# Vector engine's mask construction moved later in the input-projection loop, with the π/2 constant split off

A Trainium2 kernel in raw Bass, reviewed for correctness before it was run.

## The reference

~~~python
import math
import jax, jax.numpy as jnp
from jax import lax
import numpy as np
D_MODEL = 2048
BATCH = 1
SEQ = 256
DEPTH = 1
BW = D_MODEL // 4
N_BRANCH = 3
HG_HEADS = 4
HG_DIM = BW // HG_HEADS
HG_CHUNK = 16
S5_GROUP = 16
S5_GROUPS = BW // S5_GROUP
S5_STATE = 64
DT_MIN = 0.001
DT_MAX = 0.1
SB_HEADS = 4
SB_DIM = BW // SB_HEADS
SB_BLOCK = 128
D_FF = 256 * ((8 * D_MODEL // 3 + 255) // 256)
CONV_W = 3
EPS = 1e-6
IN_COLS = 8 * BW + N_BRANCH * D_MODEL
kernel_name = "hybrid_hgrn2_s5_stickbreak_block"
def rms_norm(x, g):
    xf = x.astype(jnp.float32)
    y = xf * lax.rsqrt(jnp.mean(xf * xf, axis=-1, keepdims=True) + EPS)
    return (y * g.astype(jnp.float32)).astype(x.dtype)
def hgrn2_mixer(q, f_logit, i_in, g, lb, norm_g):
    f32 = jnp.float32
    B_, L_, _ = q.shape
    nc = L_ // HG_CHUNK
    lb = lb.astype(f32)
    logf = jnp.logaddexp(jnp.log(lb), jnp.log1p(-lb) + jax.nn.log_sigmoid(f_logit.astype(f32)))
    k = -jnp.expm1(logf)
    def to_chunks(t):
        return t.astype(f32).reshape(B_, nc, HG_CHUNK, HG_HEADS, HG_DIM).transpose(1, 0, 3, 2, 4)
    qc, kc, vc, lfc = to_chunks(q), to_chunks(k), to_chunks(i_in), to_chunks(logf)
    causal = jnp.tril(jnp.ones((HG_CHUNK, HG_CHUNK), dtype=bool))
    def step(S, inp):
        qb, kb, vb, lfb = inp
        b = jnp.cumsum(lfb, axis=2)
        diff = b[:, :, :, None, :] - b[:, :, None, :, :]
        decay = jnp.exp(jnp.where(causal[:, :, None], diff, -jnp.inf))
        scores = jnp.einsum('bhtd,bhsd,bhtsd->bhts', qb, kb, decay)
        o = scores @ vb + jnp.einsum('bhtd,bhde->bhte', qb * jnp.exp(b), S)
        b_last = b[:, :, -1:, :]
        S_new = jnp.exp(b_last[:, :, 0, :, None]) * S + jnp.einsum(
            'bhsd,bhse->bhde', kb * jnp.exp(b_last - b), vb)
        return S_new, o
    S0 = jnp.zeros((B_, HG_HEADS, HG_DIM, HG_DIM), f32)
    _, o = lax.scan(step, S0, (qc, kc, vc, lfc))
    o = o.transpose(1, 0, 3, 2, 4).reshape(B_, L_, HG_HEADS, HG_DIM)
    o = o * lax.rsqrt(jnp.mean(o * o, axis=-1, keepdims=True) + EPS)
    o = o.reshape(B_, L_, BW) * norm_g.astype(f32) * jax.nn.silu(g.astype(f32))
    return o.astype(q.dtype)
def s5_mixer(u, a_re, a_im, b_re, b_im, c_re, c_im, d_skip, log_dt, w_glu):
    f32 = jnp.float32
    B_, L_, _ = u.shape
    uf = u.astype(f32)
    ug = uf.reshape(B_, L_, S5_GROUPS, S5_GROUP)
    dt = jnp.exp(log_dt.astype(f32))[:, None]
    lr, li = a_re.astype(f32), a_im.astype(f32)
    mag = jnp.exp(lr * dt)
    ab_re, ab_im = mag * jnp.cos(li * dt), mag * jnp.sin(li * dt)
    den = lr * lr + li * li
    nr, ni = ab_re - 1.0, ab_im
    z_re = (nr * lr + ni * li) / den
    z_im = (ni * lr - nr * li) / den
    br, bi = b_re.astype(f32), b_im.astype(f32)
    bb_re = z_re[..., None] * br - z_im[..., None] * bi
    bb_im = z_re[..., None] * bi + z_im[..., None] * br
    bu_re = jnp.einsum('gnc,blgc->blgn', bb_re, ug)
    bu_im = jnp.einsum('gnc,blgc->blgn', bb_im, ug)
    a_sc_re = jnp.broadcast_to(ab_re, bu_re.shape)
    a_sc_im = jnp.broadcast_to(ab_im, bu_im.shape)
    def combine(e1, e2):
        a1r, a1i, b1r, b1i = e1
        a2r, a2i, b2r, b2i = e2
        return (a2r * a1r - a2i * a1i, a2r * a1i + a2i * a1r,
                a2r * b1r - a2i * b1i + b2r, a2r * b1i + a2i * b1r + b2i)
    _, _, xs_re, xs_im = lax.associative_scan(combine, (a_sc_re, a_sc_im, bu_re, bu_im), axis=1)
    y = (jnp.einsum('gcn,blgn->blgc', c_re.astype(f32), xs_re)
         - jnp.einsum('gcn,blgn->blgc', c_im.astype(f32), xs_im))
    y = y.reshape(B_, L_, BW) + d_skip.astype(f32) * uf
    a = jax.nn.gelu(y)
    hg = a @ w_glu.astype(f32)
    out = hg[..., :BW] * jax.nn.sigmoid(hg[..., BW:])
    return out.astype(u.dtype)
def stick_breaking_mixer(q, k, v, q_g, k_g):
    f32 = jnp.float32
    B_, L_, _ = q.shape
    def heads(t):
        return t.astype(f32).reshape(B_, L_, SB_HEADS, SB_DIM).transpose(0, 2, 1, 3)
    qh = rms_norm(heads(q), q_g)
    kh = rms_norm(heads(k), k_g)
    vh = heads(v)
    nb = L_ // SB_BLOCK
    scale = SB_DIM ** -0.5
    outs = []
    for i in range(nb):
        n = i + 1
        qb = qh[:, :, i * SB_BLOCK:(i + 1) * SB_BLOCK]
        kb = kh[:, :, :n * SB_BLOCK].reshape(B_, SB_HEADS, n, SB_BLOCK, SB_DIM)
        vb = vh[:, :, :n * SB_BLOCK].reshape(B_, SB_HEADS, n, SB_BLOCK, SB_DIM)
        q_pos = i * SB_BLOCK + jnp.arange(SB_BLOCK)
        k_pos = jnp.arange(n * SB_BLOCK).reshape(n, SB_BLOCK)
        mask = k_pos[None] < q_pos[:, None, None]
        z = jnp.einsum('bhqd,bhnkd->bhqnk', qb, kb) * scale
        log_keep = jnp.where(mask, jax.nn.log_sigmoid(-z), 0.0)
        within = lax.cumsum(log_keep, axis=4, reverse=True) - log_keep
        blk_tot = jnp.sum(log_keep, axis=4)
        later = lax.cumsum(blk_tot, axis=3, reverse=True) - blk_tot
        w = jnp.where(mask, jnp.exp(jax.nn.log_sigmoid(z) + within + later[..., None]), 0.0)
        outs.append(jnp.einsum('bhqnk,bhnkd->bhqd', w, vb))
    o = jnp.concatenate(outs, axis=2)
    o = o.transpose(0, 2, 1, 3).reshape(B_, L_, BW)
    return o.astype(q.dtype)
def causal_depthwise_conv(u, w):
    return lax.conv_general_dilated(
        u, w[:, None, :].astype(u.dtype), window_strides=(1,), padding=[(CONV_W - 1, 0)],
        dimension_numbers=('NWC', 'WIO', 'NWC'), feature_group_count=u.shape[-1])
def setup_inputs(seed: int = 0) -> dict:
    key = jax.random.key(seed)
    ks = jax.random.split(key, 24)
    f32 = jnp.float32
    nrm = lambda k, shape, s: jax.random.normal(k, shape, f32) * s
    gain = lambda k, shape: 1.0 + 0.02 * jax.random.normal(k, shape, f32)
    return {
        "x": nrm(ks[0], (BATCH, SEQ, D_MODEL), 1.0),
        "w_in": nrm(ks[1], (DEPTH, D_MODEL, IN_COLS), D_MODEL ** -0.5),
        "norm_mix_g": gain(ks[2], (DEPTH, D_MODEL)),
        "hg_lb_logits": nrm(ks[3], (DEPTH, BW), 0.1),
        "hg_norm_g": gain(ks[4], (DEPTH, BW)),
        "s5_a_re": -0.5 + nrm(ks[5], (DEPTH, S5_GROUPS, S5_STATE), 0.01),
        "s5_a_im": math.pi * jnp.arange(S5_STATE, dtype=f32) + nrm(ks[6], (DEPTH, S5_GROUPS, S5_STATE), 0.01),
        "s5_b_re": nrm(ks[7], (DEPTH, S5_GROUPS, S5_STATE, S5_GROUP), (2 * S5_GROUP) ** -0.5),
        "s5_b_im": nrm(ks[8], (DEPTH, S5_GROUPS, S5_STATE, S5_GROUP), (2 * S5_GROUP) ** -0.5),
        "s5_c_re": nrm(ks[9], (DEPTH, S5_GROUPS, S5_GROUP, S5_STATE), (2 * S5_STATE) ** -0.5),
        "s5_c_im": nrm(ks[10], (DEPTH, S5_GROUPS, S5_GROUP, S5_STATE), (2 * S5_STATE) ** -0.5),
        "s5_d": nrm(ks[11], (DEPTH, BW), 1.0),
        "s5_log_dt": jax.random.uniform(ks[12], (DEPTH, S5_GROUPS), f32, math.log(DT_MIN), math.log(DT_MAX)),
        "s5_w_glu": nrm(ks[13], (DEPTH, BW, 2 * BW), BW ** -0.5),
        "sb_q_g": gain(ks[14], (DEPTH, SB_DIM)),
        "sb_k_g": gain(ks[15], (DEPTH, SB_DIM)),
        "w_branch": nrm(ks[16], (DEPTH, N_BRANCH, BW, D_MODEL), BW ** -0.5),
        "w_out": nrm(ks[17], (DEPTH, D_MODEL, D_MODEL), D_MODEL ** -0.5),
        "norm_ffn_g": gain(ks[18], (DEPTH, D_MODEL)),
        "w_up": nrm(ks[19], (DEPTH, D_MODEL, 2 * D_FF), D_MODEL ** -0.5),
        "conv_w": nrm(ks[20], (DEPTH, CONV_W, 2 * D_FF), CONV_W ** -0.5),
        "w_down": nrm(ks[21], (DEPTH, D_FF, D_MODEL), D_FF ** -0.5),
    }
def reference(x, w_in, norm_mix_g, hg_lb_logits, hg_norm_g, s5_a_re, s5_a_im, s5_b_re, s5_b_im,
              s5_c_re, s5_c_im, s5_d, s5_log_dt, s5_w_glu, sb_q_g, sb_k_g, w_branch, w_out,
              norm_ffn_g, w_up, conv_w, w_down):
    lb_all = jnp.cumsum(jax.nn.softmax(hg_lb_logits.astype(jnp.float32), axis=0), axis=0)
    lb_all = lb_all - lb_all[0:1]
    split_at = [BW * i for i in range(1, 9)]
    for l in range(DEPTH):
        h = rms_norm(x, norm_mix_g[l])
        proj = h @ w_in[l]
        hq, hf, hi, hg, su, sq, sk, sv, gates = jnp.split(proj, split_at, axis=-1)
        o_a = hgrn2_mixer(hq, hf, hi, hg, lb_all[l], hg_norm_g[l])
        o_b = s5_mixer(su, s5_a_re[l], s5_a_im[l], s5_b_re[l], s5_b_im[l], s5_c_re[l], s5_c_im[l],
                       s5_d[l], s5_log_dt[l], s5_w_glu[l])
        o_c = stick_breaking_mixer(sq, sk, sv, sb_q_g[l], sb_k_g[l])
        gate = jax.nn.sigmoid(gates)
        merged = (gate[..., :D_MODEL] * (o_a @ w_branch[l, 0])
                  + gate[..., D_MODEL:2 * D_MODEL] * (o_b @ w_branch[l, 1])
                  + gate[..., 2 * D_MODEL:] * (o_c @ w_branch[l, 2]))
        x = x + merged @ w_out[l]
        hf2 = rms_norm(x, norm_ffn_g[l])
        up = causal_depthwise_conv(hf2 @ w_up[l], conv_w[l])
        x = x + (jax.nn.silu(up[..., :D_FF]) * up[..., D_FF:]) @ w_down[l]
    return x
_drawn_inputs = setup_inputs
def setup_inputs(seed=0):
    import zlib
    import numpy as np
    out = dict(_drawn_inputs(seed))
    spreads = {}
    factors = {'norm_mix_g': 3.145,
     'hg_norm_g': 8.0,
     's5_a_re': 64.0,
     's5_a_im': 45.656,
     's5_b_re': 64.0,
     's5_b_im': 63.28,
     's5_c_re': 63.4,
     's5_c_im': 64.0,
     's5_log_dt': 46.64,
     'sb_q_g': 24.622,
     'sb_k_g': 26.676,
     'norm_ffn_g': 11.202}
    for name, (base, spread) in spreads.items():
        noise = np.random.default_rng([zlib.crc32(name.encode()), seed]).standard_normal(out[name].shape)
        drawn = base * np.exp(spread * noise) if base else spread * noise
        out[name] = __import__('jax').numpy.asarray(drawn.astype(out[name].dtype))
    for name, factor in factors.items():
        out[name] = (out[name] * factor).astype(out[name].dtype)
    return out
~~~

## The kernel before

This version passed the check below.

Parts that the change does not touch are left out, as marked.

~~~python
import math
from contextlib import ExitStack
import concourse.bass as bass
from concourse import mybir
F32 = mybir.dt.float32
F32R = mybir.dt.float32r
I32 = mybir.dt.int32
U8 = mybir.dt.uint8
ALU = mybir.AluOpType
ACT = mybir.ActivationFunctionType
P = 128
D_MODEL = 2048
SEQ = 256
BW = D_MODEL // 4
HEADS = BW // P
D_FF = 256 * ((8 * D_MODEL // 3 + 255) // 256)
KT = D_MODEL // P
FT = D_FF // P
CT = BW // P
N_BRANCH = 3
S5_GROUPS, S5_STATE, S5_CH = 32, 64, 16
ST = S5_GROUPS * S5_STATE // P
EPS = 1e-6
LEVELS = 8
HG_F, HG_Q, HG_I, HG_G, S5_U, SB_Q, SB_K, SB_V = range(8)
RING = 4
PIECE = 8
BANKS = 4
DOWN_PIECES = [PIECE] * (FT // PIECE) + [FT % PIECE]
IN_TILES = 8 * CT + N_BRANCH * KT
GLU_TILES = 2 * CT
BR_TILES = N_BRANCH * KT
OUT_TILES = KT
UP_TILES = 2 * FT
DOWN_TILES = KT
GLU_T = IN_TILES
BR_T = GLU_T + GLU_TILES
OUT_T = BR_T + BR_TILES
UP_T = OUT_T + OUT_TILES
DOWN_T = UP_T + UP_TILES
GLU_P = 2 * IN_TILES
BR_P = GLU_P + GLU_TILES // 2
OUT_P = BR_P + 2 * KT
UP_P = OUT_P + 2 * OUT_TILES
DOWN_P = UP_P + 2 * UP_TILES
assert all(x % RING == 0 for x in (GLU_P, BR_P, OUT_P, UP_P, DOWN_P, GLU_T, BR_T, OUT_T, UP_T, DOWN_T))
PRODUCTS = (["norm1", "s5_bT"] + ["lev0", "lev1", "hg_vT"] + [f"lev{k}" for k in range(2, LEVELS + 1)]
            + ["hg_o", "hg_ss", "q_ss", "k_ss", "sb_vT", "z0", "z1", "within0", "within1", "sb_o"]
            + ["bu0", "bu1", "bu2", "s5_y0", "bu3", "bu4", "s5_y1", "bu5", "bu6", "s5_y2", "bu7", "s5_y3", "norm2"])
M = {name: m for m, name in enumerate(PRODUCTS)}
AT = {"norm1": 6, "s5_bT": 8, "hg_vT": 14, "hg_o": 29, "hg_ss": 30, "q_ss": 34, "k_ss": 34, "sb_vT": 35,
# ... lines 52 to 55 left out
TABLE_AT = [42, 47, 54, 60]
HEAD_ORDER = [("x", 0), ("w", 0), ("x", 1), ("w", 1), ("x", 2), ("x", 3), ("w", 2), ("w", 3)]
MAGIC = 12582912.0
LN2 = math.log(2.0)
LN2_HI = 0.693359375
COARSE = 3072.0
TWO_PI = 6.283185307179586
TWO_PI_HI = 6.28125
BELOW_PI = 3.1415925
def layer(nc, xT, w_in, w_glu, w_br, w_out, w_up, w_down, norm_mix, norm_ffn, hg_gain, s5_small, s5_b, s5_c,
          s5_skip, sb_gain, conv, out):
    ctx = ExitStack()
    with ctx:
        def sb(name, shape, dt=F32, scope=None):
            return (scope or ctx).enter_context(nc.sbuf_tensor(name, shape, dt))
# ... lines 71 to 83 left out
        skip_s5 = sb("skip_s5", [P, CT])
        half_pi = sb("half_pi", [P, 1])
        taps = sb("taps", [P, UP_TILES, 3])
        rstd = sb("rstd", [P, SEQ])
# ... lines 88 to 128 left out
        T = [tmp[:, i, :] for i in range(7)]
        T4 = [t.rearrange("p (c t) -> p c t", c=4) for t in T]
        T2 = [tmp[:, i, :].rearrange("p (s t) -> p s t", t=P) for i in range(7)]
        bank = [ctx.enter_context(nc.psum_tensor(f"bank{b}", [P, 512], F32)) for b in range(BANKS)]
        pair = [ctx.enter_context(nc.psum_tensor(f"pair{b}", [P, 1024], F32)) for b in range(2)]
# ... lines 134 to 136 left out
        def S(name):
            if name not in sems:
                sems[name] = ctx.enter_context(nc.semaphore(name))
# ... lines 140 to 145 left out
        counts = {}
        def link(eng, ins, name):
            counts[name] = counts.get(name, 0) + 1
            ins.then_inc(S(name), 1)
# ... lines 150 to 198 left out
        def _(pe):
# ... lines 200 to 228 left out
            def level(k):
# ... lines 230 to 234 left out
                else:
                    pe.wait_ge(S("hg_factors"), 2 * k)
                    W = T4[4 + k % 2]
# ... lines 238 to 396 left out
        HG_FF, HG_QQ, HG_II, HG_GG, UU, SQ, SK = (group(g) for g in (HG_F, HG_Q, HG_I, HG_G, S5_U, SB_Q, SB_K))
        Z = tmp[:, 0:2, :].rearrange("p a b -> p (a b)")[:, 0:1536]
        LOG1P = tmp[:, 2:4, :].rearrange("p a b -> p (a b)")[:, 0:1536]
        SOFTP = tmp[:, 4:6, :].rearrange("p a b -> p (a b)")[:, 0:1536]
# ... lines 401 to 409 left out
        SIDX = {n: i for i, n in enumerate(("dt", "mag", "theta", "turns", "turns_lo", "r", "cos", "sin", "t1", "t2", "t3", "zr", "zi"))}
# ... lines 411 to 413 left out
        def _(act_e):
# ... lines 415 to 425 left out
            def run(name, out_, in_, func, **kw):
                link(act_e, act_e.activation(out_, in_, func, **kw), name)
            def rough_root(name, y, v):
                act_e.wait_ge(S(name + "_var"), 1)
# ... lines 430 to 435 left out
            def mixers(n):
                if n == 4:
                    act_e.wait_ge(S("s5_r"), 1)
                    run("s5_sin", s5v("sin"), s5v("r"), ACT.Sin)
                    run("s5_absr", s5v("t2"), s5v("r"), ACT.Abs)
                    run("s5_cos", s5v("cos"), s5v("t2"), ACT.Sin, scale=-1.0, bias=half_pi[:, 0:1])
                    c_im = s5_cT[:, 1, :, :, :].rearrange("p s a c -> p (s a c)")
                    run("s5_cT_signed", c_im, c_im, ACT.Copy, scale=-1.0)
# ... lines 444 to 458 left out
                for k in range(1, LEVELS + 1):
                    if n == AT[f"lev{k}"]:
# ... lines 461 to 467 left out
                        W = halves(T4[4 + k % 2], 2 ** (k - 1))
# ... lines 469 to 508 left out
                for g in range(4):
                    if n == TABLE_AT[g] + 3:
# ... lines 511 to 513 left out
                        run("s5_table", flat(cos), flat(cos), ACT.Abs)
                        run("s5_table", flat(cos), flat(cos), ACT.Sin, scale=-6.283185, bias=half_pi[:, 0:1])
                if n == 74:
                    act_e.wait_ge(S("s5_y"), CT)
# ... lines 518 to 563 left out
                    glu_split(m - 1)
            glu_split(CT - 1)
            def merged_hi(u, j):
                act_e.wait_ge(S("merged"), u + 1)
                act_e.activation(a_in[:, u, 0, :], merged[:, j % 2, :], ACT.Copy).then_inc(S("merged_hi"), 1)
            def branches(i, last):
                for j in range(RING):
                    for b in range(3):
                        if b:
                            if last and j >= 2:
                                hi(0, RING, OUT_P + 2 * (j - 2) + b - 1)
                            else:
                                hi(i, 2 * RING, BR_P + 2 * (j + 2) + b - 1, PIECE if b == 1 else CT)
                        n = i * (3 * RING) + (BR_T + 3 * j + b)
                        done, value = ((S("br_first"), i * RING + (j + 1)) if b == 0 else
                                       (piece_used, i * (2 * RING) + (BR_P + 2 * j + b)))
                        copy_half(n, 3 * j + b, done, value)
                    if not (isinstance(i, int) and i == 0 and j == 0):
                        merged_hi(i * RING + (j - 1), j - 1)
            branches(0, False)
            with act_e.Fori(1, KT // RING - 1) as i:
                branches(i, False)
            branches(KT // RING - 1, True)
            merged_hi(KT - 1, KT - 1)
            def outs(i, last):
                for j in range(BANKS):
                    for c in range(2):
                        if last and j >= 2:
                            hi(0, RING, UP_P + 2 * (j - 2) + c)
                        else:
                            hi(i, 2 * BANKS, OUT_P + 2 * (j + 2) + c)
                    copy_half(i * BANKS + (OUT_T + j), j, piece_used, i * (2 * BANKS) + (OUT_P + 2 * j + 2))
                    act_e.wait_ge(S("x1_ready"), i * BANKS + (j + 1))
                    t = i * BANKS + j
                    act_e.activation(h2[:, t, 0, :], x1[:, t, :], ACT.Copy, scale=gain_ffn[:, bass.ds(t, 1)]).then_inc(S("h2_hi"), 1)
            with act_e.Fori(0, OUT_TILES // BANKS - 1) as i:
                outs(i, False)
            outs(OUT_TILES // BANKS - 1, True)
            def tap2(t, j):
                act_e.wait_ge(S("up_scaled"), t + 1)
                if not (isinstance(t, int) and t < 4):
                    act_e.wait_ge(S("act_lo"), (t - 2) // 2 if isinstance(t, int) else conv_base(t, j))
                act_e.activation(convd[:, j % 4, :], padded[:, j % 2, 2:], ACT.Copy, scale=taps[:, t, 2:3]).then_inc(S("tap2"), 1)
            def ups(i, last):
                for j in range(BANKS):
                    first = isinstance(i, int) and i == 0
                    t = i * BANKS + j
                    if j % 2 == 1 and not (first and j < 3):
                        q = i * 2 + (j - 3) // 2
                        act_e.wait_ge(S("conv_done"), t - 1)
                        act_e.activation(silu[:, :], convd[:, (j - 3) % 4, :], ACT.Silu).then_inc(S("silu_done"), 1)
                    for c in range(2):
                        if last and j >= 2:
                            hi(0, RING, DOWN_P + 2 * (j - 2) + c)
                        else:
                            hi(i, 2 * BANKS, UP_P + 2 * (j + 2) + c)
                    if first and j == 1:
                        rough_root("norm2", root[:, :], var[:, :])
                    copy_half(i * BANKS + (UP_T + j), j, piece_used, i * (2 * BANKS) + (UP_P + 2 * j + 2))
                    if not (first and j == 0):
                        tap2_at(i, j - 1)
                    if j % 2 == 1 and not (first and j < 3):
                        hidden_hi(q, j)
            def tap2_at(i, j):
                t = i * BANKS + j
                act_e.wait_ge(S("up_scaled"), t + 1)
                if not (isinstance(i, int) and t < 4):
                    act_e.wait_ge(S("act_lo"), i * 2 + (j // 2 - 1))
                act_e.activation(convd[:, j % 4, :], padded[:, j % 2, 2:], ACT.Copy, scale=taps[:, t, 2:3]).then_inc(S("tap2"), 1)
            def hidden_hi(q, j):
                act_e.wait_ge(S("hidden"), q + 1)
                act_e.activation(act[:, q, 0, :], convd[:, (j - 2) % 4, :], ACT.Copy).then_inc(S("act_hi"), 1)
            ups(0, False)
            with act_e.Fori(1, UP_TILES // BANKS - 1) as i:
                ups(i, False)
            ups(UP_TILES // BANKS - 1, True)
            tap2_at(UP_TILES // BANKS, -1)
            act_e.wait_ge(S("conv_done"), UP_TILES)
            act_e.activation(silu[:, :], convd[:, 2, :], ACT.Silu).then_inc(S("silu_done"), 1)
            hidden_hi(FT - 1, 1)
            def downs(i, last):
                n_p = len(DOWN_PIECES)
                for j in range(BANKS):
                    for c in range(n_p):
                        p = j * n_p + RING + c
                        if not last or p < BANKS * n_p:
                            hi(i, BANKS * n_p, DOWN_P + p, DOWN_PIECES[p % n_p])
                    copy_half(i * BANKS + (DOWN_T + j), j, piece_used, i * (BANKS * n_p) + (DOWN_P + n_p * (j + 1)))
            with act_e.Fori(0, DOWN_TILES // BANKS - 1) as i:
                downs(i, False)
            downs(DOWN_TILES // BANKS - 1, True)
        @block.vector
        def _(ve):
            def lo(i, per, p0, blocks=PIECE):
                p, s = i * per + p0, p0 % RING
                ve.wait_ge(hi_ready, p + 1)
                w = slice(0, blocks * P)
                ve.tensor_tensor(w_lo[s][:, w], raw[s][:, w], w_hi[s][:, w].bitcast(F32), ALU.subtract).then_inc(lo_ready, 1)
            def add_halves(n, j, dest):
                ve.wait_ge(half_copied, n + 1)
                ve.tensor_tensor(dest, bank[j % BANKS][:, 0:SEQ], half[j % 2][:, :], ALU.add).then_inc(tile_summed, 1)
            def tt(name, out_, a, b, op):
                link(ve, ve.tensor_tensor(out_, a, b, op), name)
            def ts(name, out_, a, s1, s2, op0, op1=None):
                ins = ve.tensor_scalar(out_, a, s1, None, op0) if op1 is None else ve.tensor_scalar(out_, a, s1, s2, op0, op1)
                link(ve, ins, name)
            def stt(name, out_, a, s_, b, op0, op1):
                link(ve, ve.scalar_tensor_tensor(out_, a, s_, b, op0, op1), name)
            def inverse_root(name, v, y, t):
                ve.wait_ge(S(name + "_root"), 2)
                tt(name + "_newton", t, y, y, ALU.mult)
                stt(name + "_newton", t, t, -0.5, v, ALU.mult, ALU.mult)
                stt(name + "_rstd", y, t, 1.5, y, ALU.add, ALU.mult)
            def token_norm(name):
                ve.wait_ge(S(name + "_root"), 2)
                tt(name + "_newton", rstd[:, :], root[:, :], root[:, :], ALU.mult)
                stt(name + "_newton", rstd[:, :], rstd[:, :], -0.5, var[:, :], ALU.mult, ALU.mult)
                stt(name + "_rstd", rstd[:, :], rstd[:, :], 1.5, root[:, :], ALU.add, ALU.mult)
            def mean(name, out_, of):
                wait_product(ve, name)
                n_feat = D_MODEL if name.startswith("norm") else P
                taken(ve.tensor_scalar(out_, product(name)[:, 0:of], 1.0 / n_feat, EPS, ALU.mult, ALU.add), name)
                wait_taken(ve, name)
            def exact_exp(out_, x):
                c, n_, r, p = "s5_setup", s5v("t1"), s5v("t2"), s5v("t3")
                ts(c, n_, x, 1.0 / LN2, MAGIC, ALU.mult, ALU.add)
                ts(c, n_, n_, MAGIC, None, ALU.subtract)
                stt(c, r, n_, -LN2_HI, x, ALU.mult, ALU.add)
                stt(c, r, n_, -(LN2 - LN2_HI), r, ALU.mult, ALU.add)
                ts(c, p, r, 1.0 / math.factorial(8), None, ALU.mult)
                for d in range(7, 0, -1):
                    stt(c, p, p, 1.0 / math.factorial(d), r, ALU.add, ALU.mult)
                bits = s5v("r").bitcast(I32)
                ts(c, n_, n_, -126.0, 127.0, ALU.max, ALU.min)
                ts(c, bits, n_, 127.0, None, ALU.add)
                ts(c, bits, bits, 23, None, ALU.logical_shift_left)
                stt(c, out_, p, 1.0, s5v("r"), ALU.add, ALU.mult)
            def s5_decay(part):
                if part == 0:
                    ve.wait_ge(S("s5_landed"), 16 * 11)
                    exact_exp(s5v("dt"), s5_in[:, 2, :])
                    tt("s5_setup", s5v("zr"), s5_in[:, 0, :], s5v("dt"), ALU.mult)
                else:
                    exact_exp(s5v("mag"), s5v("zr"))
            def s5_angle():
                c, li = "s5_setup", s5_in[:, 1, :]
                tt(c, s5v("theta"), li, s5v("dt"), ALU.mult)
                ts(c, s5v("t3"), s5v("theta"), 1.0 / TWO_PI, MAGIC, ALU.mult, ALU.add)
                ts(c, s5v("t3"), s5v("t3"), MAGIC, None, ALU.subtract)
                stt(c, s5v("theta"), s5v("t3"), -TWO_PI_HI, s5v("theta"), ALU.mult, ALU.add)
                stt(c, s5v("theta"), s5v("t3"), -(TWO_PI - TWO_PI_HI), s5v("theta"), ALU.mult, ALU.add)
                ts(c, s5v("turns"), s5v("theta"), 1.0 / TWO_PI, None, ALU.mult)
                ts(c, s5v("turns_lo"), s5v("turns"), COARSE, COARSE, ALU.add, ALU.subtract)
                tt(c, s5v("t3"), s5v("turns"), s5v("turns_lo"), ALU.subtract)
                ts(c, s5v("turns"), s5v("turns_lo"), 0.0, None, ALU.add)
                ts(c, s5v("turns_lo"), s5v("t3"), 0.0, None, ALU.add)
                ts("s5_r", s5v("r"), s5v("theta"), BELOW_PI, -BELOW_PI, ALU.min, ALU.max)
            def s5_input_gain():
                c, lr, li = "s5_setup", s5_in[:, 0, :], s5_in[:, 1, :]
                ve.wait_ge(S("s5_cos"), 1)
                tt(c, s5v("cos"), s5v("cos"), s5v("mag"), ALU.mult)
                ts(c, s5v("cos"), s5v("cos"), 1.0, None, ALU.subtract)
                tt(c, s5v("sin"), s5v("sin"), s5v("mag"), ALU.mult)
                tt(c, s5v("t1"), lr, lr, ALU.mult)
                tt(c, s5v("t2"), li, li, ALU.mult)
                tt(c, s5v("t1"), s5v("t1"), s5v("t2"), ALU.add)
                link(ve, ve.reciprocal(s5v("t3"), s5v("t1")), c)
                tt(c, s5v("t1"), s5v("cos"), lr, ALU.mult)
                tt(c, s5v("t2"), s5v("sin"), li, ALU.mult)
                tt(c, s5v("t1"), s5v("t1"), s5v("t2"), ALU.add)
                tt(c, s5v("zr"), s5v("t1"), s5v("t3"), ALU.mult)
                tt(c, s5v("t1"), s5v("sin"), lr, ALU.mult)
                tt(c, s5v("t2"), s5v("cos"), li, ALU.mult)
                tt(c, s5v("t1"), s5v("t1"), s5v("t2"), ALU.subtract)
                tt(c, s5v("zi"), s5v("t1"), s5v("t3"), ALU.mult)
            def s5_input_weights(r):
                c = "s5_setup"
                b = T[0].rearrange("p (r s c) -> p r s c", r=4, c=S5_CH)
                full = [P, ST, S5_CH]
                zr, zi = (bc(s5v(x).unsqueeze(2), full) for x in ("zr", "zi"))
                out_ = T[1].rearrange("p (r s g c) -> p r s g c", r=2, s=ST, g=2)
                tt(c, b[:, 2], b[:, r], zr, ALU.mult)
                tt(c, b[:, 3], b[:, 1 - r], zi, ALU.mult)
                for g in range(2):
                    rows = slice(64 * g, 64 * g + 64)
                    tt("s5_bb", out_[rows, r, :, g, :], b[rows, 2], b[rows, 3], ALU.add if r else ALU.subtract)
            def masks():
                ve.wait_ge(S("iota"), 3)
                diff, xor = T[4][:, 0:P].bitcast(I32), T[4][:, P:2 * P].bitcast(I32)
                row = T[4][:, 2 * P:3 * P].bitcast(I32)
                link(ve, ve.memset(half_pi[:, :], TWO_PI / 4), "masks")
                link(ve, ve.tensor_tensor(xor, xor, row, ALU.bitwise_xor), "masks")
                ts("masks", eye[:, :], diff, 0.0, None, ALU.is_equal)
                ts("masks", upper[:, :], diff, 0.0, None, ALU.is_gt)
                ts("masks", lower[:, :], diff, 0.0, None, ALU.is_lt)
                for k in range(1, LEVELS):
                    stt("masks", level_mask[:, k, :], xor, float(2 ** (k - 1)), upper[:, :], ALU.is_ge, ALU.mult)
            def mixers(n):
                if n == 1:
                    masks()
                if n == 2 or n == 3:
                    s5_decay(n - 2)
                if n == 4:
                    s5_angle()
                if n == 5:
                    s5_input_gain()
                if n == 6 or n == 7:
                    s5_input_weights(n - 6)
                if n == AT["norm1"] + 1:
                    mean("norm1", var[:, :], SEQ)
                    ve.nop().then_inc(S("norm1_var"), 1)
                    token_norm("norm1")
                if n == 10:
                    ve.wait_ge(S("hg_ln"), 1)
                    wait_product(ve, "s5_bT")
                    f = flat(HG_FF)
                    stt("hg_sp", T[2], f, 0.0, T[0], ALU.max, ALU.add)
                    stt("hg_lf", T[1], f, 0.0, T[0], ALU.min, ALU.subtract)
                    link(ve, ve.memset(T[3], 0.0), "hg_ex0")
                for k in range(1, LEVELS + 1):
                    if n == AT[f"lev{k}"]:
                        W = halves(T4[4 + k % 2], 2 ** (k - 1))
                        ve.wait_ge(S("hg_decay"), 2 * k)
                        ve.tensor_tensor(W[1], W[1], halves(HG_QQ, 2 ** (k - 1))[1], ALU.mult).then_inc(S("hg_factors"), 1)
                        ve.tensor_tensor(W[0], W[0], halves(T4[2], 2 ** (k - 1))[0], ALU.mult).then_inc(S("hg_factors"), 1)
                full = [P, 8, P]
                for k in range(LEVELS + 1):
                    if n == AT[f"lev{k}"] + 1:
                        wait_product(ve, f"lev{k}")
                        ps = product(f"lev{k}").rearrange("p (s t) -> p s t", t=P)
                        if k == 0:
                            ins = ve.tensor_tensor(T2[6], ps, bc(eye[:, :].unsqueeze(1), full), ALU.mult)
                        elif k < LEVELS:
                            ins = ve.copy_predicated(T2[6], bc(level_mask[:, k:k + 1, :], full), ps)
                        else:
                            ins = ve.tensor_copy(T[0][:, 0:512], product("lev8")[:, 0:512])
                        taken(ins, f"lev{k}")
                        wait_taken(ve, f"lev{k}")
                if n == AT["hg_ss"] + 1:
                    mean("hg_ss", T[2], 1024)
                    ve.nop().then_inc(S("hg_var"), 1)
                if n == AT["hg_ss"] + 2:
                    inverse_root("hg", T[2], T[3], T[4])
                if n == AT["hg_ss"] + 3:
                    ve.wait_ge(S("hg_sig"), 1)
                    tt("hg_norm", flat(HG_GG), flat(HG_GG), T[5], ALU.mult)
                    tt("hg_norm", flat(HG_II), flat(HG_II), T[3], ALU.mult)
                    for c in range(HEADS):
                        stt("hg_out", HG_GG[:, c, :], HG_II[:, c, :], gain_hg[:, c:c + 1], HG_GG[:, c, :], ALU.mult, ALU.mult)
                if n == AT["q_ss"] + 1:
                    mean("q_ss", T[2], 1024)
                    ve.nop().then_inc(S("q_var"), 1)
                    mean("k_ss", T[5], 1024)
                    ve.nop().then_inc(S("k_var"), 1)
                if n == AT["q_ss"] + 2:
                    inverse_root("q", T[2], T[3], T[4])
                    ts("sb_gain", gain_sb[:, 0:1], gain_sb[:, 0:1], P ** -0.5, None, ALU.mult)
                    stt("q_normed", flat(SQ), flat(SQ), gain_sb[:, 0:1], T[3], ALU.mult, ALU.mult)
                if n == AT["q_ss"] + 3:
                    inverse_root("k", T[5], T[6], T[4])
                    stt("k_normed", flat(SK), flat(SK), gain_sb[:, 1:2], T[6], ALU.mult, ALU.mult)
                def causal(name, x):
                    for hh in range(2):
                        for at, step in ((0, SEQ), (512, P)):
                            v = x[:, 768 * hh + at:768 * hh + at + 2 * step].rearrange("p (i t) -> p i t", i=2)[:, :, 0:P]
                            tt(name, v, v, bc(upper[:, :].unsqueeze(1), [P, 2, P]), ALU.mult)
                if n == AT["z0"] + 2:
                    ve.wait_ge(S("sb_ln"), 1)
                    stt("sb_sp", SOFTP, Z, 0.0, LOG1P, ALU.max, ALU.add)
                    stt("sb_ls", Z, Z, 0.0, LOG1P, ALU.min, ALU.subtract)
                    causal("sb_masked", SOFTP)
                if n == AT["within0"] + 1:
                    for hh in range(2):
                        wait_product(ve, f"within{hh}")
                        z = Z[:, 768 * hh:768 * (hh + 1)]
                        taken(ve.tensor_tensor(z, z, product(f"within{hh}")[:, 0:768], ALU.subtract), f"within{hh}")
                if n == AT["within0"] + 2:
                    ve.wait_ge(S("sb_wexp"), 1)
                    causal("sb_w", Z)
                for g in range(4):
                    if n == TABLE_AT[g] + 2:
                        ve.wait_ge(S("s5_phase"), 3 * (g + 1))
                        cos, sin = s5_tables(g)
                        for i in range(4):
                            s_ = 4 * g + i
                            stt("s5_phase2", cos[:, i, :], time_f[:, :], s5v("turns_lo")[:, s_:s_ + 1], cos[:, i, :], ALU.mult, ALU.add)
                        ts("s5_phase2", flat(sin), flat(cos), MAGIC, MAGIC, ALU.add, ALU.subtract)
                        tt("s5_phase2", flat(cos), flat(cos), flat(sin), ALU.subtract)
                for k in range(8):
                    if n == AT[f"bu{k}"] + 1:
                        wait_product(ve, f"bu{k}")
                        ve.wait_ge(S("s5_table"), 3 * (k // 2 + 1))
                        if k >= 2:
                            ve.wait_ge(S("s5_x"), 2 * (k - 1))
                        cos, sin = (t[:, s5_slice(k), :] for t in s5_tables(k // 2))
                        bu = product(f"bu{k}").rearrange("p (i r t) -> p r i t", i=2, r=2)
                        re, im = bu[:, 0], bu[:, 1]
                        y_re, y_im, t0, t1 = T4[4][:, s5_slice(k), :], T4[5][:, s5_slice(k), :], T4[6][:, 0:2, :], T4[6][:, 2:4, :]
                        tt("s5_rot", y_re, re, cos, ALU.mult)
                        tt("s5_rot", t0, im, sin, ALU.mult)
                        tt("s5_rot", y_im, im, cos, ALU.mult)
                        taken(ve.tensor_tensor(t1, re, sin, ALU.mult), f"bu{k}")
                        wait_taken(ve, f"bu{k}")
                        tt("s5_rot", y_re, y_re, t0, ALU.add)
                        tt("s5_rot", y_im, y_im, t1, ALU.subtract)
                        for y in (y_re, y_im):
                            for i in range(2):
                                v = y[:, i, :]
                                link(ve, ve.tensor_tensor_scan(v, bc(s5v("mag")[:, 2 * k + i:2 * k + i + 1], [P, SEQ]), v,
                                                               0.0, ALU.mult, ALU.add), "s5_scan")
                for c in range(CT):
                    if n == AT[f"s5_y{c}"] + 1:
                        wait_product(ve, f"s5_y{c}")
                        ins = ve.scalar_tensor_tensor(UU[:, c, :], UU[:, c, :], skip_s5[:, c:c + 1], product(f"s5_y{c}")[:, 0:SEQ],
                                                      ALU.mult, ALU.add)
                        taken(ins, f"s5_y{c}")
                        wait_taken(ve, f"s5_y{c}")
                        ve.nop().then_inc(S("s5_y"), 1)
                if n == 74:
                    ve.wait_ge(S("gelu_sq"), 1)
                    ts("gelu_arg", T[4], T[4], 0.044715, 1.0, ALU.mult, ALU.add)
                    tt("gelu_arg", T[4], T[4], flat(UU), ALU.mult)
                if n == 75:
                    ve.wait_ge(S("gelu_sig"), 1)
                    tt("gelu", flat(UU), flat(UU), T[4], ALU.mult)
                if n == 76:
                    ve.wait_ge(S("glu_in_hi"), 1)
                    tt("glu_in_lo", glu_in[:, :, 1, :], UU, glu_in[:, :, 0, :].bitcast(F32), ALU.subtract)
                if n == 78:
                    for m, (o, x) in enumerate(((o_hg, HG_GG), (o_sb, HG_II))):
                        ve.wait_ge(S("o_hi"), m + 1)
                        tt("o_split", o[:, :, 1, :], x, o[:, :, 0, :].bitcast(F32), ALU.subtract)
            for kind, k in HEAD_ORDER:
                if kind == "w":
                    lo(0, RING, k)
                    continue
                for c in range(4 * k, 4 * k + 4):
                    ve.wait_ge(S("a_in_hi"), c + 1)
                    ve.scalar_tensor_tensor(a_in[:, c, 1, :], x_first[:, c, :], gain_mix[:, c:c + 1], a_in[:, c, 0, :].bitcast(F32),
                                            ALU.mult, ALU.subtract).then_inc(S("a_in_lo"), 1)
            for n in range(IN_TILES):
                for p in (2 * n + 4, 2 * n + 5):
                    lo(0, RING, p)
                add_halves(n, n, proj(n))
                mixers(n + 1)
            def glu_split(m):
                ve.wait_ge(S("o_s5_hi"), m + 1)
                ve.tensor_tensor(o_s5[:, m, 1, :], HG_FF[:, m, :], o_s5[:, m, 0, :].bitcast(F32), ALU.subtract)\
                    .then_inc(S("o_s5_lo"), 1)
            for m in range(CT):
                add_halves(GLU_T + 2 * m, 2 * m, HG_FF[:, m, :])
                add_halves(GLU_T + 2 * m + 1, 2 * m + 1, HG_QQ[:, m, :])
                lo(0, RING, BR_P + m, PIECE if m % 2 == 0 else CT)
                ve.wait_ge(S("glu_sig"), m + 1)
                tt("glu_out", HG_FF[:, m, :], HG_FF[:, m, :], HG_QQ[:, m, :], ALU.mult)
                if m:
                    glu_split(m - 1)
            glu_split(CT - 1)
            def merged_lo(u, j):
                ve.wait_ge(S("merged_hi"), u + 1)
                ve.tensor_tensor(a_in[:, u, 1, :], merged[:, j % 2, :], a_in[:, u, 0, :].bitcast(F32), ALU.subtract)\
                    .then_inc(S("merged_lo"), 1)
            def branches(i, last):
                first = isinstance(i, int) and i == 0
                for j in range(RING):
                    for b in range(3):
                        if b:
                            if last and j >= 2:
                                lo(0, RING, OUT_P + 2 * (j - 2) + b - 1)
                            else:
                                lo(i, 2 * RING, BR_P + 2 * (j + 2) + b - 1, PIECE if b == 1 else CT)
                        if not (first and j < 2):
                            ve.wait_ge(S("merged"), i * RING + (j - 1))
                        add_halves(i * (3 * RING) + (BR_T + 3 * j + b), 3 * j + b, gated[:, (3 * j + b) % 6, :])
                    if not (first and j == 0):
                        merged_lo(i * RING + (j - 1), j - 1)
            branches(0, False)
            with ve.Fori(1, KT // RING - 1) as i:
                branches(i, False)
            branches(KT // RING - 1, True)
            merged_lo(KT - 1, KT - 1)
            def outs(i, last):
                for j in range(BANKS):
                    for c in range(2):
                        if last and j >= 2:
                            lo(0, RING, UP_P + 2 * (j - 2) + c)
                        else:
                            lo(i, 2 * BANKS, OUT_P + 2 * (j + 2) + c)
                    t = i * BANKS + j
                    add_halves(i * BANKS + (OUT_T + j), j, convd[:, j, :])
# ... lines 954 to 1024 left out
        def _(pool):
            def tt(name, out_, a, b, op):
                link(pool, pool.tensor_tensor(out_, a, b, op), name)
            b = T[0].rearrange("p (r x) -> p r x", r=4)
            pool.dma_start(s5_in[:, :, :], s5_small).then_inc(S("s5_landed"), 16)
            pool.dma_start(b[:, 0:2, :], s5_b).then_inc(S("s5_landed"), 16)
            link(pool, pool.memset(s5_cT[:, :, :, :, :], 0.0), "s5_zero")
            for r in range(2):
                for g in range(2):
# ... lines 1034 to 1036 left out
            pool.dma_start(taps[:, :, :], conv).then_inc(S("s5_landed"), 16)
            link(pool, pool.memset(ones[:, :], 1.0), "ones")
            link(pool, pool.memset(T[1], 0.0), "s5_zero")
            ints = T[4].bitcast(I32)
            for c, (step, mult) in enumerate(((1, -1), (1, 0), (0, 1))):
                link(pool, pool.iota(ints[:, c * P:(c + 1) * P], [[step, P]], base=0, channel_multiplier=mult), "iota")
            link(pool, pool.iota(T[5][:, 0:SEQ].bitcast(I32), [[1, SEQ]], base=0, channel_multiplier=0), "time_i")
            link(pool, pool.tensor_copy(time_f[:, :], T[5][:, 0:SEQ].bitcast(I32)), "time_f")
            pool.wait_ge(S("x_sq"), 4)
            for m in (8, 4, 2, 1):
# ... lines 1047 to 1052 left out
            def mixers(n):
# ... lines 1054 to 1061 left out
                for g in range(4):
                    if n == TABLE_AT[g]:
# ... lines 1064 to 1068 left out
                        tt("s5_phase", cos, bc(time_f[:, :].unsqueeze(1), [P, 4, SEQ]),
                           bc(s5v("turns")[:, 4 * g:4 * g + 4].unsqueeze(2), [P, 4, SEQ]), ALU.mult)
                        link(pool, pool.tensor_scalar(flat(sin), flat(cos), MAGIC, MAGIC, ALU.add, ALU.subtract), "s5_phase")
                        tt("s5_phase", flat(cos), flat(cos), flat(sin), ALU.subtract)
                for k in range(8):
# ... lines 1074 to 1113 left out
            pool.wait_ge(S("x1_ready"), 1)
            link(pool, pool.tensor_tensor(root[:, :], x1[:, 0, :], x1[:, 0, :], ALU.mult), "x1_sq_sum")
            with pool.Fori(1, KT) as i:
                pool.wait_ge(S("x1_ready"), i + 1)
# ... lines 1118 to 1120 left out
                pool.wait_ge(S("x1_sq_sum"), i + 1)
            link(pool, pool.memset(padded[:, :, 0:2], 0.0), "pad_zero")
            pool.wait_ge(S("norm2_rstd"), 1)
            def up_scale(i):
# ... lines 1125 to 1137 left out
def kernel(**inputs):
# ... lines 1139 to 1180 left out
    for name, v in arrays.items():
        arrays[name] = v = np.ascontiguousarray(v)
        args.append(nc.dram_tensor(name, v.shape, mybir.dt.from_np(v.dtype), kind="ExternalInput").ap())
    args.append(nc.dram_tensor("out", (KT // BANKS, P, BANKS, SEQ), F32, kind="ExternalOutput").ap())
# ... lines 1185 to 1189 left out
~~~

## The change

The Vector engine builds the identity, triangular and level masks from iota tables that Pool leaves in `T[4]`. The change takes this work out of the slot after the first projection tile and puts it at `n == 9`, a step where the Vector engine has no other mixer work. The constant `half_pi` is needed earlier by the cosine at `n == 4`, so its memset stays at `n == 1` under a semaphore of its own. The aim is a shorter start of the projection loop with the same masks ready for the level products.

~~~diff
--- before.py
+++ after.py
@@ -750,17 +750,18 @@
             def masks():
                 ve.wait_ge(S("iota"), 3)
                 diff, xor = T[4][:, 0:P].bitcast(I32), T[4][:, P:2 * P].bitcast(I32)
                 row = T[4][:, 2 * P:3 * P].bitcast(I32)
-                link(ve, ve.memset(half_pi[:, :], TWO_PI / 4), "masks")
                 link(ve, ve.tensor_tensor(xor, xor, row, ALU.bitwise_xor), "masks")
                 ts("masks", eye[:, :], diff, 0.0, None, ALU.is_equal)
                 ts("masks", upper[:, :], diff, 0.0, None, ALU.is_gt)
                 ts("masks", lower[:, :], diff, 0.0, None, ALU.is_lt)
                 for k in range(1, LEVELS):
                     stt("masks", level_mask[:, k, :], xor, float(2 ** (k - 1)), upper[:, :], ALU.is_ge, ALU.mult)
             def mixers(n):
                 if n == 1:
+                    link(ve, ve.memset(half_pi[:, :], TWO_PI / 4), "half_pi")
+                if n == 9:
                     masks()
                 if n == 2 or n == 3:
                     s5_decay(n - 2)
                 if n == 4:
~~~

## The check

The check is the build for the chip, then a run in the instruction-level simulator with its race detector on. The run must end, and the outputs must be finite and agree with the reference within bounds. The ways it can end:

A. it passes
B. a data race: two accesses to the same memory (SBUF, PSUM or DRAM) that nothing orders, a PSUM bank conflict among them
C. a semaphore race: a wait that different increments can meet, or an increment or clear that is not ordered with a wait and can change what the wait sees
D. deadlock or hang: instructions wait on each other for ever, whether the build finds the cycle, the simulator stops, or the run times out
E. NaN or inf turns up in an output or on the way
F. wrong values: finite, but they differ from the reference by more than the check allows
G. a read of memory that was never written or still holds another tile's data, or an access out of bounds
H. the build refuses the kernel: no space, an operand or instruction that the hardware rules do not allow, or a check of the builder such as low-precision accumulation
I. the chip stops the program with an error

## The review, before the run

**What moved.** `masks()` held a dozen Vector instructions and one cross-engine wait, `ve.wait_ge(S("iota"), 3)`. Both, apart from the `half_pi` memset, now run at `n == 9`, after `add_halves(8)`. The question is what relied on either one happening before `n == 9`.

**`T[1]`, least trusted.**
- Pool runs `link(pool, pool.memset(T[1], 0.0), "s5_zero")` and then the three iotas that raise `iota`.
- The Vector engine writes blocks of the same `T[1]` in `s5_input_weights` at `n == 6` and `n == 7`, through `tt("s5_bb", out_[rows, r, :, g, :], ...)`. That function contains no cross-engine wait.
- Before, the iota wait at `n == 1` also placed the Vector engine after the memset, which precedes the iotas in Pool's program.

The Vector engine's remaining waits before `n == 6` are these:
- `hi_ready`, `a_in_hi` and `half_copied` come from Scalar. Through Scalar they lead to PE's tiles 0 to 5 and the loads.
- `s5_landed` at 16*11 counts DMAs. The Pool DMAs shown on it, `taps` the last, are issued before the `T[1]` memset, so their completion says nothing about it.
- `s5_cos` comes from Scalar, which waited only on `s5_r`, a Vector semaphore.

None leads back to Pool's memset. The next link is `norm1`, through Pool's sum of squares. The Vector engine waits for it in `mean("norm1", ...)` at `n == 7`, after both `s5_input_weights` calls in program order. PE's norm1 product at 6 cannot precede tile 5, so `add_halves(5)` does not carry the order to `n == 6`. Two engines therefore write the same bytes with nothing between them. In time the memset is probably long finished, but the Trainium skill's architecture page says engines synchronise only through semaphores. A happens-before detector should report the pair.

**`eye` for `s5_bT`.** The product `s5_bT` sits at 8 and turns the `T[1]` blocks on PE, which needs the identity. Its natural wait is `s5_bb`, whose four increments end at `n == 7`. Before, that implied the masks were done. Now `eye` is written only at `n == 9`, so PE could read unwritten memory, also unordered with the later write. If PE waits on `masks` explicitly, the order of its product and tile 8 matters. A product before tile 8 would deadlock, because `add_halves(8)` needs that tile. PE's code is not shown.

**Count of `masks`.** It was 1 + 1 + 3 + 7 = 12 and is now 11. A left-out wait for 12 would never be met. The diff changes no wait.

**`half_pi`: safe.** The memset at `n == 1` precedes `s5_r` at `n == 4` on the same engine, and Scalar waits for `s5_r` before using the bias. The new semaphore is raised once.

**`T[4]` iota contents: probably safe.** No visible writer touches `T[4]` between `n == 1` and `n == 9`. Level factors use `T4[4 + k % 2]` from lev1 on, and the Vector engine's `hg_sp`/`hg_lf` at `n == 10` come after the masks.

**`T[0]`: safe.** `s5_b` lands by DMA under `s5_landed`, waited for at `n == 2`.

**Later Vector users of the masks: safe.** `eye` in lev0, `level_mask` in later levels and `upper` in `causal` all follow `n == 9` on the same engine.

**Zeros of `T[1]` read by PE: safe.** PE's norm1 product depends on Pool's later sum of squares, so PE is ordered after the memset.

**Shapes, dtypes and numerics: unchanged.** The same instructions run with the same operands.

The `T[1]` write at `n == 6` comes before any trouble with `eye` at 8 or a short `masks` count, so it should be seen first.

Chances: A 5, B 67, C 1, D 11, E 3, F 2, G 10, H 1, I 0.

Forecast: B.

## The result

The version failed with a data race.

~~~text
RaceCondition: Single-core race (core 0)
WRITE(tmp) without proper synchronization with prior op WRITE(tmp) which is Pool instruction #18, but this WRITE is only synchronized with Pool instructions through #7.
Prior Instruction I-8833 :  PL Memset wait:S[ones]>=1 out=[dt.float32@tmp_set+1024:[[7168, 128], [1, 1024]]] mode=Const constant=0  update:S[s5_zero]++1
Current Instruction I-6873 : DVE TensorTensor wait:S[s5_setup]>=60 out=[dt.float32@tmp_set+1024:[[7168, 64], [32, 16], [1, 16]]] in=[dt.float32@tmp_set+512:[[7168, 64], [1, 256]], dt.float32@tmp_set+768:[[7168, 64], [1, 256]]] op=AluOpType.subtract  update:S[s5_bb]++1
~~~

## The repair

A later version passed the same check. Against the failing version:

~~~diff
--- before.py
+++ after.py
@@ -738,36 +738,40 @@
                 tt(c, s5v("zi"), s5v("t1"), s5v("t3"), ALU.mult)
             def s5_input_weights(r):
                 c = "s5_setup"
                 b = T[0].rearrange("p (r s c) -> p r s c", r=4, c=S5_CH)
                 full = [P, ST, S5_CH]
                 zr, zi = (bc(s5v(x).unsqueeze(2), full) for x in ("zr", "zi"))
                 out_ = T[1].rearrange("p (r s g c) -> p r s g c", r=2, s=ST, g=2)
                 tt(c, b[:, 2], b[:, r], zr, ALU.mult)
                 tt(c, b[:, 3], b[:, 1 - r], zi, ALU.mult)
+                ve.wait_ge(S("s5_zero"), 2)
                 for g in range(2):
                     rows = slice(64 * g, 64 * g + 64)
                     tt("s5_bb", out_[rows, r, :, g, :], b[rows, 2], b[rows, 3], ALU.add if r else ALU.subtract)
-            def masks():
+            def masks(of_levels):
                 ve.wait_ge(S("iota"), 3)
                 diff, xor = T[4][:, 0:P].bitcast(I32), T[4][:, P:2 * P].bitcast(I32)
                 row = T[4][:, 2 * P:3 * P].bitcast(I32)
+                if not of_levels:
+                    ts("masks", eye[:, :], diff, 0.0, None, ALU.is_equal)
+                    return
                 link(ve, ve.tensor_tensor(xor, xor, row, ALU.bitwise_xor), "masks")
-                ts("masks", eye[:, :], diff, 0.0, None, ALU.is_equal)
                 ts("masks", upper[:, :], diff, 0.0, None, ALU.is_gt)
                 ts("masks", lower[:, :], diff, 0.0, None, ALU.is_lt)
                 for k in range(1, LEVELS):
                     stt("masks", level_mask[:, k, :], xor, float(2 ** (k - 1)), upper[:, :], ALU.is_ge, ALU.mult)
             def mixers(n):
                 if n == 1:
                     link(ve, ve.memset(half_pi[:, :], TWO_PI / 4), "half_pi")
+                    masks(False)
                 if n == 9:
-                    masks()
+                    masks(True)
                 if n == 2 or n == 3:
                     s5_decay(n - 2)
                 if n == 4:
                     s5_angle()
                 if n == 5:
                     s5_input_gain()
                 if n == 6 or n == 7:
                     s5_input_weights(n - 6)
                 if n == AT["norm1"] + 1:
~~~

## Which parts matter

Each of these was run through the same check:

- only the part of the repair at lines 747 to 747 (from `for g in range(2):`) of the failing version: read memory that it had not written, or went out of bounds ("RuntimeError: Attempt to read data for sbuf tensor eye (id: 21) accessed memory that's uninitialized")
- the repair without its part at lines 747 to 747 (from `for g in range(2):`) of the failing version: passed the check
- the repair without its part at lines 754 to 755 (from `link(ve, ve.tensor_tensor(xor, xor, row, ALU.bitwise_xor), "masks")`) of the failing version: failed with a data race ("RaceCondition: Single-core race (core 0) / WRITE(eye) without proper synchronization with prior op READ(eye) which is PE instruction #297, but this WRITE is only synchronized with PE instructions through #289. / Prior Instruction I-709 :  PE Matmult out=[dt.float32@pair1_set+896:[[1024, 128], [1, 128]]] in=[dt.float32@eye_set:[[128, 128], [1, 128]], dt.float32@tmp_set+1920:[[7168, 128], [1, 128]]] start_tensor_calc=True stop_tensor_calc=True is_transpose=True tile_size=(128, 128) tile_position=(0, 0)  update:S[product_done]++1")

## Why

**The fault.** The change moved the call `masks()` from `n == 1` to `n == 9`, and the wait `ve.wait_ge(S("iota"), 3)` moved with it. That wait also had a second job. Pool's program has `link(pool, pool.memset(T[1], 0.0), "s5_zero")` and after it the three iotas, so a Vector engine that has seen `iota` at 3 is ordered after the memset. Before the change this held from `n == 1` on.

`s5_input_weights` runs at `n == 6` and `n == 7` and writes into `T[1]`. In the failing version it has no cross-engine wait.

**The message.**
- The current instruction writes `tmp` at offset 1024 on 64 partitions, as 16 blocks of 16 at step 32, with `subtract`. That is `out_[rows, 0, :, 0, :]`, so r = 0 and g = 0: the first `s5_bb` write, at `n == 6`.
- The value `S[s5_setup]>=60` agrees. `exact_exp` links 16 times and is called twice (32). The product into `zr` adds 1, `s5_angle` 10, `s5_input_gain` 15, and the two products in `s5_input_weights` 2. The total is 60. That semaphore is raised by the Vector engine in all these places.
- The prior instruction is the Pool memset of all 1024 columns at the same offset, Pool #18. The Vector engine was ordered only after Pool #7.

`mean("norm1", ...)` comes too late to help, since it stands after both `s5_input_weights` calls.

**A second fault behind it.** `eye` was also first written at `n == 9`. The product `s5_bT` at step 8 transposes `T[1]` on PE with `eye` as an operand. With only the added `s5_zero` wait, the check went past the race and failed with "Attempt to read data for sbuf tensor eye (id: 21) accessed memory that's uninitialized".

**The repair.**
- `masks(False)` at `n == 1`, with the early return that writes only `eye`, cures both faults. It writes `eye` in time, and its `iota` wait puts the Vector engine after the memset again. The repair without the `s5_zero` line passed.
- `ve.wait_ge(S("s5_zero"), 2)` cures the `T[1]` race directly. `s5_zero` is raised first by the `s5_cT` memset and second by the `T[1]` memset. Beside the early `iota` wait it is not needed, but it states the dependence where the write is.
- The part at lines 754 to 755 must stay. Without it both calls build every mask, so `eye` is written again at `n == 9`, and the check reported that write against PE's transpose of the last `T[1]` block. The Vector engine waits for `s5_bT` only at `n == 10`.
- Both orderings are real ones. Neither merely quiets the checker.

The `half_pi` memset has no part in this, and the repair leaves it alone. The level masks, `upper` and `lower` stay at `n == 9`, and the check passes with them there.

**Not settled.** Which event gave the order up to Pool #7 is not shown. Neither are PE's own waits before `s5_bT`, nor how the `s5_setup` wait came to stand on the instruction.

## On a chip

The skill's architecture overview says that engines run in parallel and synchronise only through semaphores, so a late memset could zero finished `s5_bb` values; by the code the memset is issued early, so this looks unlikely, and no chip run is shown. The late `eye` is the likelier harm in the same version: if PE gets there first, as the message suggests it did in the simulated run with only the `s5_zero` wait, it would transpose with whatever the memory held and could give wrong values.

## The review in hindsight

The forecast was right, in letter and in place. The deciding step was to ask what else the moved wait had ordered: "Before, the iota wait at `n == 1` also placed the Vector engine after the memset, which precedes the iotas in Pool's program." The review then went through the waits left before `n == 6` (`hi_ready`, `a_in_hi`, `half_copied`, `s5_landed`, `s5_cos`), found none that leads back to the memset, and saw that `mean("norm1", ...)` stands after both writes. The tool names exactly this pair.

It also named the late `eye` among the troubles that would show after the `T[1]` write, which the run with only the added wait confirmed, though it gave a deadlock (11) slightly more weight than an unwritten read (10). Its doubt about a left-out wait for 12 `masks` increments is closed by the repair: that version still makes 11 and passes.

## What to carry to other kernels

When a block that begins with a cross-engine wait is moved later, list everything the same engine does between the old place and the new one, and check each buffer there against what the producer did before raising that semaphore. A wait on one result may silently order an earlier write to another buffer, so put a wait on that write's own semaphore beside its user. Then check that each value the block makes is still ordered, by a semaphore, before its first reader on every other engine. If a value has to stay early, remove its later write as well, since a second write can race with that reader.
